# A change to a kernel

A Trainium2 kernel in raw Bass. Each change is traced through the code before it is run; then its result is given, and at the end why.

## The inputs

From the reference program:

~~~python
D_MODEL = 1024
BATCH = 1
SEQ = 512
DEPTH = 2
DEC_BATCH = 1
DEC_SEQ = 32
PAST_LEN = 512
CHUNK = 64
N_RET_HEADS = 4
RET_DK = 128
RET_DV = 256
RET_ROPE_THETA = 10000.0
N_DIFF_HEADS = 8
DIFF_HD = 64
DIFF_ROT = DIFF_HD // 4
ROPE_THETA = 500000.0
Q_BLOCK = 128
D_FF = 2816
CONV_W = 3
EPS = 1e-6
RET_QK = N_RET_HEADS * RET_DK
RET_V = N_RET_HEADS * RET_DV
DIFF_W = N_DIFF_HEADS * 2 * DIFF_HD
SPLITS = (RET_QK, RET_QK, RET_V, RET_V, DIFF_W, DIFF_W, DIFF_W, D_MODEL, D_MODEL)
IN_W = sum(SPLITS)
kernel_name = 'hybrid_retention_diffattn_streaming_step'
_drawn_inputs = setup_inputs
def setup_inputs(seed: int = 0) -> dict:
    key = jax.random.key(seed)
    ks = jax.random.split(key, 24)
    def nrm(k, shape, scale):
        return jax.random.normal(k, shape, jnp.float32) * scale
    return {
        'x_prompt': nrm(ks[0], (BATCH, SEQ, D_MODEL), 1.0),
        'x_sample': nrm(ks[1], (DEC_BATCH, DEC_SEQ, D_MODEL), 1.0),
        'cache_k': nrm(ks[2], (DEPTH, DEC_BATCH, PAST_LEN, N_DIFF_HEADS, 2 * DIFF_HD), 1.0),
        'cache_v': nrm(ks[3], (DEPTH, DEC_BATCH, PAST_LEN, N_DIFF_HEADS, 2 * DIFF_HD), 1.0),
        'state_ret': nrm(ks[4], (DEPTH, DEC_BATCH, N_RET_HEADS, RET_DK, RET_DV), 0.5),
        'state_conv': nrm(ks[5], (DEPTH, DEC_BATCH, CONV_W - 1, 2 * D_FF), 1.0),
        'norm1_g': 1.0 + nrm(ks[6], (DEPTH, D_MODEL), 0.05),
        'w_in': nrm(ks[7], (DEPTH, D_MODEL, IN_W), D_MODEL ** -0.5),
        'ret_norm_g': 1.0 + nrm(ks[8], (DEPTH, RET_DV), 0.05),
        'q_norm_g': 1.0 + nrm(ks[9], (DEPTH, DIFF_HD), 0.05),
        'k_norm_g': 1.0 + nrm(ks[10], (DEPTH, DIFF_HD), 0.05),
        'lambda_q1': nrm(ks[11], (DEPTH, DIFF_HD), 0.1),
        'lambda_k1': nrm(ks[12], (DEPTH, DIFF_HD), 0.1),
        'lambda_q2': nrm(ks[13], (DEPTH, DIFF_HD), 0.1),
        'lambda_k2': nrm(ks[14], (DEPTH, DIFF_HD), 0.1),
        'diff_norm_g': 1.0 + nrm(ks[15], (DEPTH, 2 * DIFF_HD), 0.05),
        'w_branch_a': nrm(ks[16], (DEPTH, RET_V, D_MODEL), RET_V ** -0.5),
        'w_branch_b': nrm(ks[17], (DEPTH, DIFF_W, D_MODEL), DIFF_W ** -0.5),
        'w_out': nrm(ks[18], (DEPTH, D_MODEL, D_MODEL), D_MODEL ** -0.5),
        'norm2_g': 1.0 + nrm(ks[19], (DEPTH, D_MODEL), 0.05),
        'w_up': nrm(ks[20], (DEPTH, D_MODEL, 2 * D_FF), D_MODEL ** -0.5),
        'conv_w': nrm(ks[21], (DEPTH, CONV_W, 2 * D_FF), CONV_W ** -0.5),
        'conv_b': nrm(ks[22], (DEPTH, 2 * D_FF), 0.02),
        'w_down': nrm(ks[23], (DEPTH, D_FF, D_MODEL), D_FF ** -0.5),
    }
def setup_inputs(seed=0):
    import zlib
    import numpy as np
    out = dict(_drawn_inputs(seed))
    spreads = {}
    factors = {'conv_b': 2.787}
    for name, (base, spread) in spreads.items():
        noise = np.random.default_rng([zlib.crc32(name.encode()), seed]).standard_normal(out[name].shape)
        drawn = base * np.exp(spread * noise) if base else spread * noise
        out[name] = __import__('jax').numpy.asarray(drawn.astype(out[name].dtype))
    for name, factor in factors.items():
        out[name] = (out[name] * factor).astype(out[name].dtype)
    return out
~~~

## The kernel

This version passes the check below. Parts that the changes do not touch are left out, as marked.

~~~python
from contextlib import ExitStack
import numpy as np
import concourse.bass as bass
from concourse import mybir
F32 = mybir.dt.float32
F32R = mybir.dt.float32r
ALU = mybir.AluOpType
ACT = mybir.ActivationFunctionType
AX = mybir.AxisListType.X
ds = bass.ds
P = 128
DEPTH = 2
D_MODEL = 1024
SEQ = 512
DEC = 32
PAST = 512
TOK = SEQ + DEC
HALF = TOK // 2
NT = SEQ // P
TILES = NT + 1
ROWS = [P] * NT + [DEC]
RET_HEADS, RET_DK, RET_DV = 4, 128, 256
# ... lines 23 to 28 left out
UC = 256
# ... lines 30 to 39 left out
def shape_tables():
    f = np.float32
    pos = np.zeros((P, TILES), f)
    for m in range(NT):
        pos[:, m] = m * P + np.arange(P)
    pos[:DEC, NT] = PAST + np.arange(DEC)
    def rope(half, theta):
        inv = (f(theta) ** (-np.arange(half, dtype=f) / f(half))).astype(f)
        ang = (pos[:, :, None] * inv).astype(f)
        return np.cos(ang).astype(f), np.sin(ang).astype(f)
    rc, rs = rope(RET_DK // 2, 10000.0)
# ... lines 51 to 70 stand in the diff
        self.keys = {}
# ... lines 72 to 111 left out
    def at(self, sem, key=None, k=None):
        if k is None:
            k = self.known.keys[(self.phase, sem, key)] if self.known else 1
        k = max(k, self.waited.get(sem, k))
        self.waited[sem] = k
        if self.known is None:
            return self.handles(sem), 1
        c = self.known
        if self.phase == "P":
            return self.handles(sem), k
        value = c.per.get("P", {}).get(sem, 0) + k
        if self.phase == "end":
            return self.handles(sem), value + DEPTH * c.layer(sem)
        value += c.start(self.phase).get(sem, 0)
        if c.layer(sem):
            value = self.layer * c.layer(sem) + value
        each = c.per.get(self.phase, {}).get(sem, 0)
        if self.index is not None and each:
            value = self.index * each + value
        return self.handles(sem), value
    def own(self):
        sem, k = self.last or (self.step, self.here.get(self.step, 0))
        return self.at(sem, k=k)
    def up(self, sem, key=None, n=1):
        self.here[sem] = self.here.get(sem, 0) + n
        if key is not None and self.first():
            assert (self.phase, sem, key) not in self.seen.keys, (self.phase, sem, key)
            self.seen.keys[(self.phase, sem, key)] = self.here[sem]
        if n == 1:
            self.last = (sem, self.here[sem])
        return self.handles(sem), n
# ... lines 143 to 148 left out
def program(nc, A, known):
# ... lines 150 to 152 left out
    with ctx:
# ... lines 154 to 157 left out
        def sb(name, shape, dt=F32, stack=ctx):
            return stack.enter_context(nc.sbuf_tensor(name, shape, dt))
# ... lines 160 to 165 left out
        sout = sq[:, 1, 0:2 * RET_DV].rearrange("p (b e) -> p b e", b=2)
# ... lines 167 to 174 left out
        hl1 = sb("hl1", [P, KC, 2, TOK], F32R)
        xs = sb("xs", [P, KC, DEC])
# ... lines 177 to 183 stand in the diff
            nonlocal at
            at += n
            return small[:, at - n:at]
        ident = take(P)
        rcos = take(TILES * 64).rearrange("p (m d) -> p m d", m=TILES)
# ... lines 189 to 196 stand in the diff
        vecs = par[:, :, 0:NVEC]
# ... lines 198 to 212 left out
        sTs_x = sb("sTs", [P, P])
        qx = sb("qx", [P, P])
        mix = ExitStack()
        mer = sb("mer", [P, KC, TOK], F32, mix)
# ... lines 217 to 224 stand in the diff
            qs = sb("qs", [P, 2, P], F32, s)
            kdT = sb("kdT", [P, 2, 2, SEQ], F32R, s)
# ... lines 227 to 236 left out
            sums = sb("sums", [P, 2, 2], F32, s)
# ... lines 238 to 254 stand in the diff
            tb = sb("tb", [P, KC, TOK], F32, s)
            with ExitStack() as s2:
                squares_of_dif = sb("squares_of_dif", [P, TILES, 512], F32, s2)
            hl2 = sb("hl2", [P, KC, 2, TOK], F32R, s)
# ... lines 259 to 261 left out
            up = sb("up", [P, 2, 2, GP + 2], F32, s)
# ... lines 263 to 276 left out
        def pv(bank, rows, n, off=0):
            return ps[0:rows, BANK[bank] + off:BANK[bank] + off + n]
# ... lines 279 to 313 left out
        def sync_program(S):
# ... lines 315 to 339 left out
            for l in S.layers():
                for phase, _ in ORDER:
                    for i in S.bodies(phase):
# ... lines 343 to 348 left out
                        if phase == "D":
# ... lines 350 to 359 left out
                            e.wait_ge(*S.at("dve_step", ("rope", "k")))
# ... lines 361 to 363 left out
                            e.wait_ge(*S.at("dve_free_s0", ("rest", "v")))
                            kv_store(S, e, l, i, "v", vd)
                        elif phase == "R":
                            for j, what in enumerate(us):
                                load_unit(phase, j, what)
                                if j == 1:
# ... lines 370 to 374 left out
                                    e.wait_ge(*S.at("dve_free_o", k=0))
# ... lines 376 to 383 stand in the diff
                            for j, what in enumerate(us):
                                load_unit(phase, j, what)
                        if phase == "G" and l == DEPTH - 1:
                            for n in range(1, 2 * KC):
                                if n % 2 or n == 2 * KC - 2:
                                    h = span(n % 2) if n >= 2 * KC - 2 else slice(0, TOK)
                                    e.wait_ge(*S.at(f"dve_free_{down_bank(n)}", ("x", n)))
                                    e.dma_start(A["y"][n // 2][:, h], x[:, n // 2, h]).then_inc(*S.up("y_out", n=16))
            e.wait_ge(*S.at("y_out", k=(KC + 1) * 16))
            e.wait_ge(*S.at("kv_out", k=0))
            e.wait_ge(*S.at("st_out0", k=0))
# ... lines 395 to 407 left out
            def power(n, key, at=0, sem="dve_step"):
# ... lines 409 to 478 left out
        def pe_program(S):
            e = S.e
            free = {}
            def acquire(bank, act=0, dve=0):
                if bank not in free:
                    free[bank] = {"act": 0, "dve": 0, "last": ("act", "dve")}
                b = free[bank]
                for who in b["last"]:
                    e.wait_ge(*S.at(f"{who}_free_{bank}", k=b[who]))
                b["last"] = tuple(w for w, n in (("act", act), ("dve", dve)) if n)
                b["act"] += act
                b["dve"] += dve
# ... lines 491 to 576 left out
            def feature_transposes(src, bank, key, act, dve):
                acquire(bank, act, dve)
                for m in range(TILES):
                    ins = e.transpose(pv(bank, P, P, m * P), src(m), ident)
                ins.then_inc(*S.up("s_ready", key))
# ... lines 582 to 587 left out
            for _ in S.layers():
# ... lines 589 to 606 left out
                for p in S.bodies("D"):
# ... lines 608 to 667 left out
                    def scores(n):
# ... lines 669 to 683 left out
                        else:
# ... lines 685 to 687 left out
                            st = qs[:, hh, :]
# ... lines 689 to 753 left out
                for _ in S.bodies("R"):
                    start()
                    tile[0] = 0
                    for hh in range(RET_HEADS):
# ... lines 758 to 761 left out
                        if hh:
                            for m in range(NT):
# ... lines 764 to 836 stand in the diff
# ... lines 837 to 923 left out
                for _ in S.bodies("F"):
# ... lines 925 to 934 stand in the diff
# ... lines 935 to 945 left out
        def act_program(S):
# ... lines 947 to 1008 left out
            for l in S.layers():
# ... lines 1010 to 1169 left out
                for _ in S.bodies("R"):
# ... lines 1171 to 1176 left out
                    def scale_ret(hh, m):
# ... lines 1178 to 1180 left out
                        e.activation(v, v, ACT.Copy, scale=rsr[0:r, m:m + 1]).then_inc(
                            *S.up("act_step", key=("oret", hh) if m == NT else None))
                    for hh in range(RET_HEADS):
                        for u in range(3):
                            if hh == 0 and u == 0:
                                continue
                            for m in TILE_ORDER:
                                bank = "to"[hh > 0] if u == 1 and m == NT else f"mm{t % 2}"
# ... lines 1189 to 1196 stand in the diff
                                    e.wait_ge(*S.at("dve_free_t", ("os", hh - 1)))
                                    e.wait_ge(*S.at("dve_free_" + "to"[hh > 0], ("rest", hh, 1)))
                                key = (("rk", "vr", "gr")[u], hh, m)
# ... lines 1200 to 1202 left out
                                if m < NT:
                                    e.wait_ge(*S.at("mm_ready", ("N", j, m)))
                                    if u == 2:
# ... lines 1206 to 1215 stand in the diff
                                else:
                                    rest_copy(bank, ("N", j, m), prev, scaled=u < 2)
                                    prev = (f"dve_free_{bank}", ("rest", hh, u)) if u < 2 else ("dve_step", ("rest", hh, u))
                                    sample_bank = bank
                                if u == 2 and m == 1:
                                    e.wait_ge(*S.at(f"dve_free_{sample_bank}", ("gsum", hh)))
# ... lines 1222 to 1225 left out
                                if u == 0 and m < NT:
                                    scale_ret(hh - 1, m)
# ... lines 1228 to 1253 stand in the diff
                    for m in range(TILES):
                        scale_ret(RET_HEADS - 1, m)
# ... lines 1256 to 1412 left out
        def squares(S, e, hh, ib):
            r = ROWS[ib]
            bank = "to"[ib % 2]
            key = ("o", hh, ib) if ib < NT else ("os", hh)
            e.wait_ge(*S.at(f"dve_free_{bank}", key))
            e.wait_ge(*S.own())
            e.activation(ret_squares[0:r, :], pv(bank, r, RET_DV), ACT.Square, accum_out=ssr[0:r, ib, hh:hh + 1]).then_inc(
                *S.up(f"act_free_{bank}", key))
        def dve_program(S):
            e = S.e
            def mean(n, width, key, at=0, sums=None, sem="dve_step"):
# ... lines 1424 to 1487 left out
                e.tensor_tensor(v[:, 0:2, :], v[:, 0:2, :], v[:, 2:4, :], ALU.mult).then_inc(*S.up("dve_step"))
                e.wait_ge(*S.own())
                e.tensor_reduce(lam_sum[:, 2 * l:2 * l + 2], v[:, 0:2, :], AX, ALU.add).then_inc(*S.up("lam_ready"))
            for l in S.layers():
# ... lines 1492 to 1509 left out
                    e.tensor_tensor(lam[:, l:l + 1], lam[:, l:l + 1], lamc[:, l:l + 1], ALU.subtract).then_inc(*S.up("dve_step"))
# ... lines 1511 to 1513 left out
                    e.tensor_copy(sgn[DEC:2 * DEC, l:l + 1], lam[0:DEC, l:l + 1]).then_inc(*S.up("dve_step"))
                    e.wait_ge(*S.own())
                    e.tensor_tensor(gd[:, l:l + 1], vecs[:, l, 18:19], lamc[:, 2 + l:3 + l], ALU.mult).then_inc(*S.up("dve_step"))
# ... lines 1517 to 1521 left out
                    e.tensor_scalar(hr[:, :], rs1[:, :], 0.5, None, ALU.mult).then_inc(*S.up("dve_step"))
# ... lines 1523 to 1529 left out
                        ins.then_inc(*(S.up("dve_step") if g else S.up(sem, key)))
                for p in S.bodies("D"):
# ... lines 1532 to 1545 left out
                    def qk_apply(buf, name, v):
# ... lines 1547 to 1554 left out
                        t1, t2 = (rt[:, k, :].rearrange("p (m h d) -> p m h d", m=TILES, h=4) for k in (0, 1))
                        e.wait_ge(*S.own())
                        e.tensor_tensor(t1, x2, s, ALU.mult).then_inc(*S.up("dve_step"))
                        e.wait_ge(*S.own())
                        e.tensor_tensor(t2, x1, s, ALU.mult).then_inc(*S.up("dve_step"))
                        e.wait_ge(*S.own())
                        e.tensor_tensor(x1, x1, c, ALU.mult).then_inc(*S.up("dve_step"))
                        e.wait_ge(*S.own())
                        e.tensor_tensor(x2, x2, c, ALU.mult).then_inc(*S.up("dve_step"))
                        e.wait_ge(*S.own())
                        e.tensor_tensor(x1, x1, t1, ALU.subtract).then_inc(*S.up("dve_step"))
                        e.wait_ge(*S.own())
                        e.tensor_tensor(x2, x2, t2, ALU.add).then_inc(*S.up("dve_step", key=("rope", name)))
# ... lines 1568 to 1657 left out
                for _ in S.bodies("R"):
                    e.wait_ge(*S.at("act_free_o", k=0))
                    sum_of_sample(2 * 4 - 1, "osum_done", "osum")
                    for hh in range(RET_HEADS):
                        head = hh
# ... lines 1663 to 1666 left out
                        else:
                            for m in (2, 3):
                                e.wait_ge(*S.at(f"act_free_mm{(t0 + m + 1) % 2}", ("rk", hh, m)))
                        if hh:
                            e.wait_ge(*S.at("t_ready", ("os", hh - 1)))
# ... lines 1672 to 1679 stand in the diff
                            e.scalar_tensor_tensor(out=vrh[:, 1, m, :], in0=pv(bank, P, UC), scalar=rs1[:, m:m + 1],
                                                   in1=vrh[:, 0, m, :].bitcast(F32), op0=ALU.mult, op1=ALU.subtract).then_inc(
                                *S.up(f"dve_free_{bank}", ("vr", hh, m)))
                        if hh:
                            e.wait_ge(*S.at("s_ready", ("snew", hh - 1)))
                        e.wait_ge(*S.own())
                        e.tensor_tensor(t1, x2, s, ALU.mult).then_inc(*S.up("dve_step"))
                        e.wait_ge(*S.own())
                        e.tensor_tensor(t2, x1, s, ALU.mult).then_inc(*S.up("dve_step"))
                        e.wait_ge(*S.own())
                        e.tensor_tensor(x1, x1, c, ALU.mult).then_inc(*S.up("dve_step"))
                        value_lo(0)
                        e.wait_ge(*S.own())
                        e.tensor_tensor(x2, x2, c, ALU.mult).then_inc(*S.up("dve_step"))
                        value_lo(1)
                        e.wait_ge(*S.own())
# ... lines 1696 to 1716 stand in the diff
                            e.wait_ge(*S.own())
# ... lines 1718 to 1738 stand in the diff
                            key = ("o", hh, ib) if ib < NT else ("os", hh)
                            e.wait_ge(*S.at(f"{'to'[ib % 2]}_ready", key))
                            e.wait_ge(*S.own())
                            g = oret[0:r, 2 * head:2 * head + 2, ib, :]
                            e.tensor_tensor(g, pv(bank, r, RET_DV).rearrange("p (t d) -> p t d", t=2), g, ALU.mult).then_inc(
                                *S.up(f"dve_free_{bank}", key))
                        bank = f"mm{(t0 + 9) % 2}"
                        e.wait_ge(*S.at(f"act_free_{bank}", ("rest", "N", 3 * hh + 1, 4)))
                        for g in (2, 3):
                            e.wait_ge(*S.own())
                            e.tensor_tensor(rest[:, :], ps[g * DEC:(g + 1) * DEC, BANK[bank]:BANK[bank] + UC], rest[:, :], ALU.add).then_inc(
                                *S.up("dve_step"))
                        e.wait_ge(*S.own())
# ... lines 1752 to 1778 stand in the diff
                        e.wait_ge(*S.own())
                        g = oret[0:DEC, 2 * hh:2 * hh + 2, NT, :]
                        e.scalar_tensor_tensor(out=g, in0=g, scalar=1.0, in1=rest[:, 0:UC].rearrange("p (t d) -> p t d", t=2),
                                               op0=ALU.add, op1=ALU.mult).then_inc(
                            *S.up("dve_step", key=("rest", hh, 2)))
                        gated(NT)
                        e.wait_ge(*S.at("s_ready", ("snew", hh)))
                        e.wait_ge(*S.at("sin_in", ("s", hh)))
# ... lines 1787 to 1794 stand in the diff
                        e.wait_ge(*S.own())
                        e.tensor_scalar(msr[:, :], ssr[:, :, head], 1.0 / RET_DV, EPS,
                                        ALU.mult, ALU.add).then_inc(*S.up("dve_step", key=("ms", "ret", hh)))
                        e.wait_ge(*S.at("pool_step", ("rstd", "ret", hh)))
                        e.tensor_tensor(rsr[:, :], rsr[:, :], rs1[:, :], ALU.mult).then_inc(*S.up("dve_step", key=("rsr", hh)))
                for _ in S.bodies("M"):
                    e.wait_ge(*S.at("act_free_o", k=0))
                    e.wait_ge(*S.at("act_free_t", k=0))
                    def sums_of_dif(q):
                        e.wait_ge(*S.at("act_step", ("sqd", q)))
                        e.wait_ge(*S.own())
                        e.tensor_reduce(ss[:, q * 20:q * 20 + 20], squares_of_dif[:, :, :].rearrange("p m (h d) -> p (m h) d", h=4), AX, ALU.add).then_inc(
# ... lines 1807 to 1906 left out
                def feed_forward(phase):
# ... lines 1908 to 1930 left out
                    def gated(j):
                        e.wait_ge(*S.at("act_step", ("th", j)))
                        e.wait_ge(*S.own())
                        e.scalar_tensor_tensor(out=th[:, :], in0=th[:, :], scalar=1.0, in1=ca[:, 1, :],
                                               op0=ALU.add, op1=ALU.mult).then_inc(*S.up("dve_step"))
# ... lines 1936 to 2018 left out
_INS = ["cache_v", "state_ret"]
# ... lines 2020 to 2024 left out
def lay_out(inputs):
    arrays = {n: np.ascontiguousarray(inputs[n]) for n in _INS}
# ... lines 2027 to 2062 left out
    vectors = [inputs[n] for n in ("norm1_g", "norm2_g", "ret_norm_g", "diff_norm_g")] + [inputs["norm1_g"][::-1]]
# ... lines 2064 to 2070 stand in the diff
    from concourse.bass_utils import run_bass_kernel_spmd
    arrays = lay_out(inputs)
# ... lines 2073 to 2083 left out
~~~

## The check

Each version is built for the chip and then run in the instruction-level simulator with its race detector on. The run must end, and the outputs must be finite and agree with the reference within bounds. A version can fail by a data race, a semaphore race, a deadlock, NaN or inf, wrong values, a read of memory that it has not written, or a refusal by the build. The simulator fills memory that was never written with NaN and refuses most reads of bytes that still belong to an earlier tile.

## Change 1, to the kernel above

~~~diff
--- before.py
+++ after.py
@@ -51,20 +51,20 @@
     dc, dsn = rope(DIFF_ROT // 2, 500000.0)
     log_g = np.log1p(-np.exp2(-5.0 - np.arange(RET_HEADS, dtype=f))).astype(f)
     ks = f(RET_DK ** -0.5)
-    rel = np.arange(SEQ, dtype=f)[None, :] - np.arange(P, dtype=f)[:, None]
-    decay = np.where(rel[:, None, :] >= 0, np.exp(log_g[None, :, None] * np.maximum(rel, 0)[:, None, :]), 0) * ks
-    zeta = np.zeros((P, TILES, RET_HEADS), f)
+    causal = (np.arange(P)[None, :] >= np.arange(P)[:, None]).astype(f)
+    zeta = np.zeros((P, TILES, 2, RET_HEADS), f)
     for m in range(NT):
-        zeta[:, m] = np.exp(log_g * (SEQ - 1.0 - pos[:, m:m + 1])) * ks
-    zeta[:DEC, NT] = np.exp(log_g * (DEC - 1.0 - np.arange(DEC, dtype=f)[:, None])) * ks
-    xi = np.exp(log_g[:, None] * (np.arange(DEC, dtype=f) + 1.0))
+        zeta[:, m, 0] = np.exp(log_g * (pos[:, m:m + 1] - (SEQ - 1.0)))
+        zeta[:, m, 1] = np.exp(log_g * (SEQ - 1.0 - pos[:, m:m + 1])) * ks
+    zeta[:DEC, NT, 0] = np.exp(log_g * (np.arange(DEC, dtype=f)[:, None] - (DEC - 1.0)))
+    zeta[:DEC, NT, 1] = np.exp(log_g * (DEC - 1.0 - np.arange(DEC, dtype=f)[:, None])) * ks
     lam = [0.8 - 0.6 * np.exp(-0.3 * l) for l in range(DEPTH)]
     small = np.concatenate([
         np.eye(P, dtype=f), rc.reshape(P, -1), rs.reshape(P, -1), dc.reshape(P, -1), dsn.reshape(P, -1),
-        zeta.reshape(P, -1), np.broadcast_to(xi.reshape(1, -1), (P, RET_HEADS * DEC)),
+        zeta.reshape(P, -1), causal,
         np.broadcast_to(np.exp(log_g * f(DEC))[None], (P, RET_HEADS)),
         np.broadcast_to(np.array([[lam[0], lam[1], 1 - lam[0], 1 - lam[1]]]), (P, 4))], axis=1)
-    return small.astype(f), np.ascontiguousarray(decay.astype(f).reshape(P, RET_HEADS * SEQ))
+    return np.ascontiguousarray(small.astype(f))
 class Counts:
     def __init__(self):
         self.per = {}
@@ -177,7 +177,7 @@
         whi = sb("whi", [P, 2, UNIT], F32R)
         wlo = sb("wlo", [P, 2, UNIT], F32R)
         raw = sb("raw", [P, 2, UNIT])
-        nsmall = P + 2 * TILES * 64 + 2 * TILES * 8 + TILES * 4 + 4 * DEC + 4 + 4
+        nsmall = P + 2 * TILES * 64 + 2 * TILES * 8 + TILES * 8 + P + 4 + 4
         small = sb("small", [P, nsmall])
         at = 0
         def take(n):
@@ -189,8 +189,8 @@
         rsin = take(TILES * 64).rearrange("p (m d) -> p m d", m=TILES)
         dcos = take(TILES * 8).rearrange("p (m d) -> p m d", m=TILES)
         dsin = take(TILES * 8).rearrange("p (m d) -> p m d", m=TILES)
-        zeta = take(TILES * 4).rearrange("p (m h) -> p m h", m=TILES)
-        xi = take(4 * DEC).rearrange("p (h i) -> p h i", h=4)
+        zeta = take(TILES * 8).rearrange("p (m v h) -> p m v h", m=TILES, v=2)
+        causal = take(P)
         g32 = take(4)
         lamc = take(4)
         par = sb("par", [P, DEPTH, NVEC + 12 * FT + 2 * DIFF_HD])
@@ -217,8 +217,7 @@
         base = ExitStack()
         with ExitStack() as s:
             rawq = sb("rawq", [P, TILES, UC], F32, s)
-        sT_hi = sb("sT_hi", [P, NT * UC], F32R, base)
-        rk_sample = sb("rk_sample", [P, UC], F32, base)
+        sb("rk_space", [P, TILES, UC], F32, base)
         rk = rawq
         with ExitStack() as s:
             qdT = sb("qdT", [P, 2, 2, SEQ], F32R, s)
@@ -238,17 +237,16 @@
             rinv = sb("rinv", [P, 4, 3], F32, s)
         osum = rt[0:DEC, 0, 0:HW]
         with ExitStack() as s:
-            with ExitStack() as s2:
-                sT_raw = sb("sT_raw", [P, 1280], F32, s2)
-                kz_raw = sb("kz_raw", [P, TILES, RET_DK], F32, s2)
-            sT = sb("sT", [P, 1280], F32R, s)
-            kz = sb("kz", [P, TILES, RET_DK], F32R, s)
+            zq = sb("zq", [P, TILES, 2, RET_DK], F32, s)
+            sT_raw = sb("sT_raw", [P, NT, P], F32, s)
+            sT = sb("sT", [P, 2, NT, P], F32R, s)
+            kz = sb("kz", [P, NT, RET_DK], F32R, s)
+            past = sb("past", [P, 2, NT - 1, RET_DV], F32R, s)
+            state_sum = sb("state_sum", [P, RET_DV], F32, s)
             vrh = sb("vrh", [P, 2, NT, UC], F32R, s)
-            sT_hi2 = sb("sT_hi2", [P, 2 * P], F32R, s)
             qrT = sb("qrT", [P, 2, TOK], F32R, s)
             krT = sb("krT", [P, TILES * P], F32R, s)
             kzh = sb("kzh", [P, NT, RET_DK], F32R, s)
-            decay = sb("decay", [P, SEQ], F32, s)
             oret = sb("oret", [P, KC, TILES, P], F32, s)
         base.close()
         with ExitStack() as s:
@@ -376,8 +374,7 @@
                                     e.wait_ge(*S.at("act_free_o", k=0))
                                 if j % 3 == 1 and j < 11:
                                     h = j // 3
-                                    e.wait_ge(*(S.at("dve_free_s1", ("snew", h - 1)) if h else S.at("dve_free_s1", k=0)))
-                                    e.dma_start(decay[:, :], A["tab_decay"][:, h * SEQ:(h + 1) * SEQ]).then_inc(*S.up("decay_in", ("d", h), n=16))
+                                    e.wait_ge(*(S.at("dve_free_s0", ("snew", h - 1)) if h else S.at("dve_free_s0", k=0)))
                                     e.dma_start(sin[:, :], A["state_ret"][ds(l, 1), 0, h:h + 1]
                                                 .rearrange("a h d e -> d (a h e)")).then_inc(*S.up("sin_in", ("s", h), n=16))
                         else:
@@ -764,73 +761,69 @@
                                 n_tile(u, m, hl1, act=1)
                         for m in range(NT):
                             n_tile(u + 1, m, hl1, act=1, dve=1)
-                        e.wait_ge(*S.at("dve_step", ("rope", hh)))
+                        e.wait_ge(*S.at("dve_step", ("zq", hh)))
                         for v in range(2):
-                            feature_transposes(lambda m: rk[:, m, v * P:(v + 1) * P], f"s{v}", ("qk", hh, v), 1, 1)
+                            feature_transposes(lambda m: zq[:, m, v, :], f"s{v}", ("qk", hh, v), 1, 1)
                         def key_part(b):
                             return krT if b == 0 else krT_lo
-                        def rscores(jb):
-                            n = SEQ - jb * P
-                            if jb == 0:
-                                e.wait_ge(*S.at("act_free_s1", ("qk", hh, 1)))
-                                e.wait_ge(*S.at("dve_free_s1", ("qk", hh, 1)))
-                                acquire("s0", dve=2)
-                            if jb == 2:
-                                acquire("s1", dve=2)
-                            bank = "s0" if jb < 2 else "s1"
-                            for i, (a, b) in enumerate(((0, 0), (1, 0), (0, 1))):
-                                ins = e.matmul(pv(bank, P, n, (jb % 2) * 512), key_part(b)[:, jb * P:(jb + 1) * P], qrT[:, a, jb * P:SEQ],
-                                               start=(i == 0), stop=(i == 2))
-                            ins.then_inc(*S.up("s_ready", ("ret", hh, jb)))
+                        def block_scores():
+                            e.wait_ge(*S.at("act_free_s1", ("qk", hh, 1)))
+                            e.wait_ge(*S.at("dve_free_s1", ("qk", hh, 1)))
+                            acquire("s0", dve=2)
+                            for b in range(NT):
+                                tokens = slice(b * P, (b + 1) * P)
+                                for i, (q, k) in enumerate(((0, 0), (1, 0), (0, 1))):
+                                    ins = e.matmul(pv("s0", P, P, b * P), key_part(k)[:, tokens], qrT[:, q, tokens], start=(i == 0), stop=(i == 2))
+                            ins.then_inc(*S.up("s_ready", ("ret", hh)))
+                            for i, (q, k) in enumerate(((0, 0), (1, 0), (0, 1))):
+                                ins = e.matmul(pv("s0b", P, DEC), key_part(k)[:, SEQ:SEQ + P], qrT[:, q, SEQ:TOK], start=(i == 0), stop=(i == 2))
+                            ins.then_inc(*S.up("s_ready", ("rets", hh)))
+                        def state(m):
+                            bank = PART_BANKS[m % 2]
+                            acquire(bank, dve=1)
+                            if m == 0:
+                                e.wait_ge(*S.at("dve_free_mm0", ("vr", hh, 2)))
+                                e.wait_ge(*S.at("dve_free_mm1", ("vr", hh, 3)))
+                                e.wait_ge(*S.at("dve_step", ("kz_lo", hh)))
+                            for i, (z, v) in enumerate(((kzh, 0), (kzh, 1), (kz, 0))):
+                                ins = e.matmul(pv(bank, P, RET_DV), z[:, m, :], vrh[:, v, m, :], start=(i == 0), stop=(i == 2))
+                            ins.then_inc(*S.up("s_ready", ("part", hh, m)))
                         def outs(ib):
                             bank = "to"[ib % 2]
                             acquire(bank, act=1, dve=1)
-                            e.wait_ge(*S.at("dve_step", ("sT_lo", hh, ib)))
+                            e.wait_ge(*S.at("dve_step", ("sT_lo", hh)))
                             if hh == 0 and ib == 1:
                                 e.wait_ge(*S.at("osum_done", "osum"))
-                            if ib == 0:
-                                e.wait_ge(*S.at("dve_free_mm0", ("vr", hh, 2)))
-                                e.wait_ge(*S.at("dve_free_mm1", ("vr", hh, 3)))
-                            for jb in range(ib + 1):
-                                o = SOFF[jb] + (ib - jb) * P
-                                hi = sT_hi_part(jb)[:, (ib - jb) * P:(ib - jb + 1) * P]
-                                for i, (s, v) in enumerate(((hi, 0), (hi, 1), (sT[:, o:o + P], 0))):
-                                    ins = e.matmul(pv(bank, P, RET_DV), s, vrh[:, v, jb, :],
-                                                   start=(jb == 0 and i == 0), stop=(jb == ib and i == 2))
+                            for i, (a, v) in enumerate(((0, 0), (0, 1), (1, 0))):
+                                ins = e.matmul(pv(bank, P, RET_DV), sT[:, a, ib, :], vrh[:, v, ib, :], start=(i == 0), stop=(ib == 0 and i == 2))
+                            if ib:
+                                e.wait_ge(*S.at("dve_step", ("past_lo", hh, ib - 1)))
+                                for i, (a, v) in enumerate(((0, 0), (0, 1), (1, 0))):
+                                    ins = e.matmul(pv(bank, P, RET_DV), qrT[:, a, ib * P:(ib + 1) * P], past[:, v, ib - 1, :], start=False, stop=(i == 2))
                             ins.then_inc(*S.up(("t_ready", "o_ready")[ib % 2], ("o", hh, ib)))
                         j = u + 2
                         n_tile(j, 4, hl1, act=1, dve=1)
                         n_tile(j, 0, hl1, dve=1, act=1)
-                        rscores(0)
-                        rscores(1)
+                        block_scores()
+                        state(0)
                         n_tile(j, 1, hl1, dve=1, act=1)
-                        rscores(2)
-                        rscores(3)
+                        state(1)
+                        outs(0)
                         n_tile(j, 2, hl1, dve=1, act=1)
-                        outs(0)
+                        state(2)
                         outs(1)
-                        acquire("s0", dve=1)
-                        for i, (a, b) in enumerate(((0, 0), (1, 0), (0, 1))):
-                            ins = e.matmul(pv("s0", P, DEC), key_part(b)[:, SEQ:SEQ + P], qrT[:, a, SEQ:TOK], start=(i == 0), stop=(i == 2))
-                        ins.then_inc(*S.up("s_ready", ("rets", hh)))
                         n_tile(j, 3, hl1, dve=1, act=1)
+                        state(3)
                         outs(2)
                         outs(3)
-                        acquire("s0", act=1)
-                        e.wait_ge(*S.at("dve_step", ("kz_lo", hh)))
-                        for m in range(NT):
-                            for i, (z, v) in enumerate(((kzh, 0), (kzh, 1), (kz, 0))):
-                                ins = e.matmul(pv("s0", P, RET_DV), z[:, m, :], vrh[:, v, m, :], start=(m == 0 and i == 0),
-                                               stop=(m == NT - 1 and i == 2))
-                        ins.then_inc(*S.up("s_ready", ("sfin", hh)))
+                        acquire("s0", dve=1)
+                        e.matmul(pv("s0", P, RET_DV), zq[:, NT, 1, :], rk[:, NT, :], start=True, stop=True).then_inc(
+                            *S.up("s_ready", ("snew", hh)))
                         acquire("t", act=1, dve=1)
                         e.wait_ge(*S.at("sin_in", ("s", hh)))
                         e.matmul(pv("t", P, RET_DV), sTs_x[:, :], rk[:, NT, :], start=True, stop=False)
                         e.matmul(pv("t", P, RET_DV), qx[:, :], sin[:, :], start=False, stop=True).then_inc(
                             *S.up("t_ready", ("os", hh)))
-                        acquire("s1", dve=1)
-                        e.matmul(pv("s1", P, RET_DV), kz_raw[:, NT, :], rk[:, NT, :], start=True, stop=True).then_inc(
-                            *S.up("s_ready", ("snew", hh)))
                 for _ in S.bodies("M"):
                     start()
                     tile[0] = 0
@@ -925,10 +918,7 @@
                     feed_forward("F")
                 for _ in S.bodies("G"):
                     feed_forward("G")
-        SOFF = [0, 512, 896, 1152]
-        def sT_hi_part(jb):
-            n = SEQ - jb * P
-            return sT_hi2[:, 0:n] if jb == 2 else sT_hi[:, (0, 512, 0, 896)[jb]:(0, 512, 0, 896)[jb] + n]
+        PART_BANKS = ("s1", "s1b")
         FILL = ([("g", t, c) for t in range(4) for c in range(KC)] + [("s", 0, KC - 1)]
                 + [("q", t, c) for t in range(NT) for c in range(KC)])
         FILL_FIRST = 18
@@ -1189,8 +1179,7 @@
                                 t += int(bank not in ("t", "o"))
                                 j = 3 * hh + u - 1
                                 if m == NT and hh and u == 0:
-                                    e.wait_ge(*S.at("dve_step", ("kz", hh - 1)))
-                                    e.wait_ge(*S.at("s_ready", ("qk", hh - 1, 1)))
+                                    e.wait_ge(*S.at("dve_step", ("zq", hh - 1)))
                                 if m == NT and hh and u == 1:
                                     e.wait_ge(*S.at("s_ready", ("snew", hh - 1)))
                                 if m == NT and hh and u == 2:
@@ -1206,10 +1195,12 @@
                                         e.wait_ge(*S.own())
                                         e.activation(oret[:, 2 * hh:2 * hh + 2, m, :], pv(bank, P, UC).rearrange("p (t d) -> p t d", t=2), ACT.Tanh,
                                                      scale=hr[:, m:m + 1]).then_inc(*S.up(f"act_free_{bank}", key))
-                                        for jb in ((0, 1), (2, 3), (), ())[m]:
-                                            o, n = SOFF[jb], SEQ - jb * P
-                                            e.wait_ge(*S.at(("dve_free_s0", "dve_free_s1")[jb // 2], ("sT", hh, jb)))
-                                            e.activation(sT_hi_part(jb), sT_raw[:, o:o + n], ACT.Copy).then_inc(*S.up("act_step", key=("sT", hh, jb)))
+                                        if m == 0:
+                                            e.wait_ge(*S.at("dve_free_s0", ("sT", hh)))
+                                            e.activation(sT[:, 0, :, :], sT_raw[:, :, :], ACT.Copy).then_inc(*S.up("act_step", key=("sT", hh)))
+                                        if m < NT - 1:
+                                            e.wait_ge(*S.at(f"dve_free_{PART_BANKS[m % 2]}", ("part", hh, m)))
+                                            e.activation(past[:, 0, m, :], state_sum[:, :], ACT.Copy).then_inc(*S.up("act_step", key=("past", hh, m)))
                                     else:
                                         e.activation((rk[:, m, :], vrh[:, 0, m, :])[u], pv(bank, P, UC), ACT.Copy, scale=rs1[:, m:m + 1]).then_inc(
                                             *S.up(f"act_free_{bank}", key))
@@ -1228,26 +1219,20 @@
                                     if m == NT - 1:
                                         scale_ret(hh - 1, NT)
                                 if u == 2 and m in (2, 3):
-                                    for ib in ((0, 1) if m == 2 else (2, 3)):
-                                        squares(S, e, hh, ib)
+                                    squares(S, e, hh, m - 2)
                             if u == 1:
                                 for v, dst in ((0, qrT[:, 0, :]), (1, krT[:, :])):
                                     e.wait_ge(*S.at("s_ready", ("qk", hh, v)))
                                     e.wait_ge(*S.own())
                                     e.activation(dst, pv(f"s{v}", P, (TOK, TILES * P)[v]), ACT.Copy).then_inc(
                                         *S.up(f"act_free_s{v}", ("qk", hh, v)))
-                                e.wait_ge(*S.at("dve_step", ("kz", hh)))
-                                e.activation(kzh[:, :, :], kz_raw[:, 0:NT, :], ACT.Copy).then_inc(*S.up("act_step", key=("kzh", hh)))
-                        e.wait_ge(*S.at("s_ready", ("sfin", hh)))
-                        if hh:
-                            e.wait_ge(*S.at("st_out0", ("st", hh - 1)))
-                        else:
-                            e.wait_ge(*S.at("st_out0", k=0))
-                        e.wait_ge(*S.own())
-                        e.activation(sout[:, 0, :], pv("s0", P, RET_DV), ACT.Copy).then_inc(*S.up("act_free_s0", ("sfin", hh)))
+                                e.wait_ge(*S.at("dve_step", ("zq", hh)))
+                                e.activation(kzh[:, :, :], zq[:, 0:NT, 1, :], ACT.Copy).then_inc(*S.up("act_step", key=("kzh", hh)))
+                        squares(S, e, hh, 2)
+                        squares(S, e, hh, 3)
                         squares(S, e, hh, NT)
-                        for b, (name, w, key) in enumerate((("state_ret_prompt", "act_free_s0", ("sfin", hh)),
-                                                            ("state_ret_sample", "dve_free_s1", ("snew", hh)))):
+                        for b, (name, w, key) in enumerate((("state_ret_prompt", "dve_free_s1b", ("part", hh, NT - 1)),
+                                                            ("state_ret_sample", "dve_free_s0", ("snew", hh)))):
                             e.wait_ge(*S.at(w, key))
                             e.dma_start(A[name][ds(l, 1), 0, hh:hh + 1].rearrange("a h d e -> d (a h e)"),
                                         sout[:, b, :]).then_inc(*S.up(f"st_out{b}", ("st", hh), n=16))
@@ -1672,8 +1657,8 @@
                         rv = rk[:, :, :].rearrange("p m (v d) -> p m v d", v=2)
                         x1, x2 = rv[:, :, :, 0:64], rv[:, :, :, 64:128]
                         c, s = (t.unsqueeze(2).broadcast_to([P, TILES, 2, 64]) for t in (rcos, rsin))
-                        t1 = sT_raw[:, 0:TILES * 128].rearrange("p (m v d) -> p m v d", m=TILES, v=2)
-                        t2 = kz_raw[:, :, :].rearrange("p m (v d) -> p m v d", v=2)
+                        t1, t2 = (zq[:, :, :, :].rearrange("p m v d -> p (m v d)")[:, k * TILES * P:(k + 1) * TILES * P].rearrange(
+                            "p (m v d) -> p m v d", m=TILES, v=2) for k in range(2))
                         def value_lo(m):
                             bank = f"mm{(t0 + 5 + m) % 2}"
                             e.wait_ge(*S.at(f"act_free_{bank}", ("vr", hh, m)))
@@ -1696,21 +1681,26 @@
                         e.tensor_tensor(x1, x1, t1, ALU.subtract).then_inc(*S.up("dve_step"))
                         e.wait_ge(*S.own())
                         e.tensor_tensor(x2, x2, t2, ALU.add).then_inc(*S.up("dve_step", key=("rope", hh)))
+                        e.wait_ge(*S.own())
+                        e.tensor_tensor(zq[:, :, :, :], rk[:, :, :].rearrange("p m (v d) -> p m v d", v=2),
+                                        zeta[:, :, :, head:head + 1].broadcast_to([P, TILES, 2, P]), ALU.mult).then_inc(
+                            *S.up("dve_step", key=("zq", hh)))
                         value_lo(2)
-                        e.wait_ge(*S.own())
-                        e.tensor_tensor(kz_raw[:, :, :], rk[:, :, P:2 * P], zeta[:, :, head:head + 1].broadcast_to([P, TILES, P]), ALU.mult).then_inc(
-                            *S.up("dve_step", key=("kz", hh)))
                         value_lo(3)
                         e.wait_ge(*S.at("s_ready", ("qk", hh, 1)))
                         sample_sum(rk[0:DEC, NT, :], "to"[hh > 0], ("N", 3 * hh, 4), hh, 1)
                         e.wait_ge(*S.at("act_free_s0", ("qk", hh, 0)))
                         e.wait_ge(*S.own())
-                        e.tensor_tensor(qx[:, 0:DEC], pv("s0", P, DEC, SEQ), xi[:, head, :], ALU.mult).then_inc(
+                        e.tensor_scalar(qx[:, 0:DEC], pv("s0", P, DEC, SEQ), g32[:, head:head + 1], None, ALU.mult).then_inc(
                             *S.up("dve_step", key=("qx0", hh)))
                         for v, hi_part, lo_part in ((0, qrT[:, 0, :], qrT[:, 1, :]), (1, krT[:, :], krT_lo[:, :])):
                             e.wait_ge(*S.at(f"act_free_s{v}", ("qk", hh, v)))
                             e.tensor_tensor(lo_part, pv(f"s{v}", P, (TOK, TILES * P)[v]), hi_part.bitcast(F32), ALU.subtract).then_inc(
                                 *S.up(f"dve_free_s{v}", ("qk", hh, v)))
+                        e.wait_ge(*S.at("act_step", ("kzh", hh)))
+                        e.wait_ge(*S.own())
+                        e.tensor_tensor(kz[:, :, :], zq[:, 0:NT, 1, :], kzh[:, :, :].bitcast(F32), ALU.subtract).then_inc(
+                            *S.up("dve_step", key=("kz_lo", hh)))
                         def gate(m):
                             bank = f"mm{(t0 + 10 + m) % 2}"
                             e.wait_ge(*S.at(f"act_free_{bank}", ("gr", hh, m)))
@@ -1718,21 +1708,36 @@
                             g = oret[:, 2 * hh:2 * hh + 2, m, :]
                             e.scalar_tensor_tensor(out=g, in0=g, scalar=1.0, in1=pv(bank, P, UC).rearrange("p (t d) -> p t d", t=2),
                                                    op0=ALU.add, op1=ALU.mult).then_inc(*S.up(f"dve_free_{bank}", ("gr", hh, m)))
-                        def decayed_lo(jb):
-                            o, n = SOFF[jb], SEQ - jb * P
-                            e.wait_ge(*S.at("act_step", ("sT", hh, jb)))
-                            e.wait_ge(*S.own())
-                            e.tensor_tensor(sT[:, o:o + n], sT_raw[:, o:o + n], sT_hi_part(jb).bitcast(F32), ALU.subtract).then_inc(
-                                *S.up("dve_step", key=("sT_lo", hh, jb)))
-                        def decayed(jb):
-                            n = SEQ - jb * P
-                            bank = ("s0", "s1")[jb // 2]
-                            e.wait_ge(*S.at("s_ready", ("ret", hh, jb)))
-                            if jb == 0:
-                                e.wait_ge(*S.at("decay_in", ("d", hh)))
-                            e.wait_ge(*S.own())
-                            e.tensor_tensor(sT_raw[:, SOFF[jb]:SOFF[jb] + n], pv(bank, P, n, (jb % 2) * 512), decay[:, 0:n], ALU.mult).then_inc(
-                                *S.up(f"dve_free_{bank}", ("sT", hh, jb)))
+                        def masked():
+                            e.wait_ge(*S.at("s_ready", ("ret", hh)))
+                            e.wait_ge(*S.own())
+                            e.tensor_tensor(sT_raw[:, :, :], pv("s0", P, SEQ).rearrange("p (b i) -> p b i", b=NT),
+                                            causal.unsqueeze(1).broadcast_to([P, NT, P]), ALU.mult).then_inc(*S.up("dve_free_s0", ("sT", hh)))
+                            e.wait_ge(*S.at("s_ready", ("rets", hh)))
+                            e.wait_ge(*S.own())
+                            e.tensor_tensor(sTs_x[0:DEC, 0:DEC], pv("s0b", DEC, DEC), causal[0:DEC, 0:DEC], ALU.mult).then_inc(
+                                *S.up("dve_free_s0", ("sTs", hh)))
+                        def masked_lo():
+                            e.wait_ge(*S.at("act_step", ("sT", hh)))
+                            e.wait_ge(*S.own())
+                            e.tensor_tensor(sT[:, 1, :, :], sT_raw[:, :, :], sT[:, 0, :, :].bitcast(F32), ALU.subtract).then_inc(
+                                *S.up("dve_step", key=("sT_lo", hh)))
+                        def part_sum(m):
+                            bank = PART_BANKS[m % 2]
+                            e.wait_ge(*S.at("s_ready", ("part", hh, m)))
+                            if m == NT - 1:
+                                e.wait_ge(*(S.at("st_out0", ("st", hh - 1)) if hh else S.at("st_out0", k=0)))
+                            e.wait_ge(*S.own())
+                            if m == 0:
+                                ins = e.tensor_copy(state_sum[:, :], pv(bank, P, RET_DV))
+                            else:
+                                ins = e.tensor_tensor(sout[:, 0, :] if m == NT - 1 else state_sum[:, :], pv(bank, P, RET_DV), state_sum[:, :], ALU.add)
+                            ins.then_inc(*S.up(f"dve_free_{bank}", ("part", hh, m)))
+                        def part_lo(m):
+                            e.wait_ge(*S.at("act_step", ("past", hh, m)))
+                            e.wait_ge(*S.own())
+                            e.tensor_tensor(past[:, 1, m, :], state_sum[:, :], past[:, 0, m, :].bitcast(F32), ALU.subtract).then_inc(
+                                *S.up("dve_step", key=("past_lo", hh, m)))
                         def gated(ib):
                             bank = "to"[ib % 2]
                             r = ROWS[ib]
@@ -1752,27 +1757,20 @@
                         e.tensor_tensor(rest[:, 0:UC], pv(bank, DEC, UC), rest[:, 0:UC], ALU.add).then_inc(
                             *S.up(f"dve_free_{bank}", ("gsum", hh)))
                         gate(0)
-                        decayed(0)
-                        decayed(1)
-                        decayed_lo(0)
-                        decayed_lo(1)
+                        masked()
+                        part_sum(0)
+                        masked_lo()
+                        part_lo(0)
                         gate(1)
-                        decayed(2)
-                        decayed(3)
-                        decayed_lo(2)
-                        decayed_lo(3)
+                        part_sum(1)
+                        gated(0)
+                        part_lo(1)
                         gate(2)
-                        gated(0)
+                        part_sum(2)
                         gated(1)
-                        e.wait_ge(*S.at("s_ready", ("rets", hh)))
-                        e.wait_ge(*S.own())
-                        e.tensor_tensor(sTs_x[0:DEC, 0:DEC], pv("s0", DEC, DEC), decay[0:DEC, 0:DEC], ALU.mult).then_inc(
-                            *S.up("dve_free_s0", ("sTs", hh)))
-                        e.wait_ge(*S.at("act_step", ("kzh", hh)))
-                        e.wait_ge(*S.own())
-                        e.tensor_tensor(kz[:, 0:NT, :], kz_raw[:, 0:NT, :], kzh[:, :, :].bitcast(F32), ALU.subtract).then_inc(
-                            *S.up("dve_step", key=("kz_lo", hh)))
+                        part_lo(2)
                         gate(3)
+                        part_sum(3)
                         gated(2)
                         gated(3)
                         e.wait_ge(*S.at("act_step", ("gs", hh)))
@@ -1787,8 +1785,8 @@
                         e.wait_ge(*(S.at("st_out1", ("st", hh - 1)) if hh else S.at("st_out1", k=0)))
                         e.wait_ge(*S.own())
                         e.scalar_tensor_tensor(out=sout[:, 1, :], in0=sin[:, :], scalar=g32[:, head:head + 1],
-                                               in1=pv("s1", P, RET_DV), op0=ALU.mult, op1=ALU.add).then_inc(
-                            *S.up("dve_free_s1", ("snew", hh)))
+                                               in1=pv("s0", P, RET_DV), op0=ALU.mult, op1=ALU.add).then_inc(
+                            *S.up("dve_free_s0", ("snew", hh)))
                         if hh + 1 < RET_HEADS:
                             sample_sum(rk[0:DEC, NT, :], f"mm{(t0 + 14) % 2}", ("N", 3 * hh + 2, 4), hh + 1, 0)
                         e.wait_ge(*S.at("act_free_t", ("os", hh)))
@@ -2064,7 +2062,7 @@
     arrays["params"] = np.ascontiguousarray(
         np.concatenate([columns(a) for a in vectors + conv] + [copies("q_norm_g", "k_norm_g")], axis=2))
     arrays["lambdas"] = np.ascontiguousarray(copies("lambda_q1", "lambda_q2", "lambda_k1", "lambda_k2"))
-    arrays["tab_small"], arrays["tab_decay"] = shape_tables()
+    arrays["tab_small"] = shape_tables()
     return arrays
 def kernel(**inputs):
     import concourse.bacc as _bacc
~~~

### Trace

1. The hunks in order.
- Tables: `decay` and `xi` go; `zeta` gains a q/k axis; `causal` is added; `nsmall` and `take` follow.
- SBUF: `rk_space` replaces `sT_hi` and `rk_sample`. New tensors are `zq`, `past`, `state_sum`; `sT_raw`, `sT`, `kz` are reshaped.
- Sync: the decay load goes; the `sin` load waits on `dve_free_s0`.
- PE: transposes read `zq`; `block_scores` writes `s0` and `s0b`; `state(m)` writes `s1` and `s1b`; `outs` reads `past`; `snew` moves to `s0`.
- ACT: the keys `rope` and `kz` give way to `zq`; copies into `sT[:, 0]` and `past[:, 0]`; `squares` reordered; new store waits.
- DVE: `t1`, `t2` alias `zq`; `masked`, `part_sum`, `part_lo`; `sout[:, 0]` is now written by DVE.
- Host: one table.

2. Arithmetic. With g the head's decay, q is scaled by g^(i-511) and k by g^(511-j)·ks, so the product is g^(i-j)·ks. For head 0, ln g = -0.03175, and g^-511 = e^16.2, about 1.1e7, which is finite. The hi/lo split keeps relative error, and the scale cancels in each product. `past[m]` sums kz·v over blocks 0..m, and q·past gives g^(i-j). The sample uses g^(i-31)·g^32 = g^(i+1), the old `xi`. Column count: zeta 40, causal 128, in the order of `take`. The values agree.

3. Aliases. Does dropping `rk_sample` expose `rk`? `rk_space` is 5·256·4 = 5120 bytes per partition, the size of `rawq`; the old pair was 4096 + 1024. `zq` holds 1280 floats and `t1`, `t2` take 640 each. R-phase growth, in bytes: new 5120+2048+4096+2048+6144+1024 = 20480; old 5120+2560+1024+2048 = 10752 (raw tensors aliased). The growth is 9728; the other allocations are left out, so no total can be formed. `BANK` is left out too, so the existence of `s0b` and `s1b` is not printed. The old code used offset 512 in both `s0` and `s1`, so each spans two banks.

4. Reuse of `zq` in the next head. DVE writes `t1` after `e.wait_ge(*S.at("s_ready", ("snew", hh - 1)))`. The Trainium skill, "PSUM — Partial Sum Buffer", states that matmuls complete in program order, so the transposes and the `snew` read of `zq[:, NT, 1, :]` are finished. ACT's `kzh` read is covered by DVE's wait on ("kzh", hh). That closes it.

5. Bank `s1b` on trip hh = 0. The qk transposes write 640 columns from `s1`, so the sample tile lands in the second bank. `acquire("s1b")` tracks only `dve_free_s1b`. Is `state(1)` ordered after the readers? `block_scores` waits on `act_free_s1` and `dve_free_s1` for ("qk", hh, 1) first, so yes. In reverse, head hh+1's transposes acquire `s1`, which covers ("part", hh, 2) but not `part_sum(3)`. PE waits on ("zq", hh+1), issued by DVE after `part_sum(3)` through a chain of `own()` waits. Ordered. The first `acquire("s1b")` waits on `act_free_s1b` with k=0; other users of that semaphore are left out.

6. Bank `s0`. `masked` reads `s0` while PE may write `s0b`, a different bank. Four groups share `s0`, each finished before the next `start`, so clearing bits harms nothing. `acquire("s0", dve=2)` matches increments "sT" and "sTs"; the `snew` acquire waits for both. `dve_free_s0` gets 4 increments per head (qk, sT, sTs, snew) against acquires of 1+2+1.

7. `state_sum`. DVE `part_sum(0)` writes it and increments `dve_free_s1`; ACT waits on that key and copies; `part_lo(0)` waits on ("past", hh, 0) and reads. `part_sum(1)` follows `gate(1)`, with `own()` in each, so it comes after ACT's read and `part_lo(0)`. Trips 1 and 2 repeat this. In `part_sum`, `own()` refers to the preceding `gate`, which itself waited on the earlier instruction. One PSUM input only, which is legal.

8. `past` and `sT` across heads. ACT writes `past[:, 0, 0]` of head hh+1 after DVE's part_sum, which follows PE's `state(0)` and hence `outs(3)` of hh. `sT[:, 0]` likewise, through "ret". ACT's read of `sT_raw` is covered by `masked_lo`.

9. Deadlock check, head 0, u = 2.
- ACT: tanh 0, copy sT, copy past 0, tanh 1, copy past 1, a wait on "gsum", tanh 2, past 2, squares 0, tanh 3, squares 1.
- `squares(0)` waits on `dve_free_t` ("o", hh, 0), from `gated(0)`, which needs `outs(0)`; that needs `sT_lo` and the bank `t`, last used by earlier sample work. All earlier.
- `outs(1)` needs `past_lo` 0, issued before `gate(1)`.
- `state(2)` acquires `s1` after `part_sum(0)`; `state(0)` needs `kz_lo`, now issued before `gate(0)`, needing ACT's `kzh` at the end of u = 1.
- `outs(2)` acquires `t`, needing ACT squares 0, which follows past 2 and so `part_sum(2)`, after `gate(2)` and `state(2)`, both issued earlier. It needs `past_lo` 1, earlier as well.
- `outs(3)` acquires `o`, needing squares 1, after tanh 3, whose tile precedes `state(3)`. `past_lo` 2 comes before `gate(3)`.
- The final `acquire("t")` needs squares 2, available.
No cycle appears. `part_sum(3)` waits on the previous head's store, issued at the end of ACT's head hh-1.

10. Removed waits.
- `sTs_x`: PE read it after `acquire("s0", act=1)` waited on "sTs". Now the `snew` acquire precedes the `t` matmul and carries that wait. The next head's write follows "rets".
- `qx0` precedes the `dve_free_s0` qk increment in DVE order; `sT_lo` chains by `own()` after it. The lo subtractions carry no `own()`, yet `kz_lo` waits on the last one, and later `own()` steps on `dve_step` exceed the qx0 count.
- `krT_lo`: its definition is left out, so any alias with reshaped tensors cannot be traced.
- ACT overwrites `rk[:, m, :]` for m < NT after ("zq", hh-1), the last reader of those tiles. The dropped transpose wait is unneeded, since transposes now read `zq`.
- `vr` waits moved to `state(0)`, which precedes `outs(0)`.

11. Bank `s0` read collisions. `qx` and ACT's qk copy are ordered by `act_free_s0`. `state(0)` into `s1` follows the qk waits. The `snew` matmul takes `zq[:, NT, 1, :]` over 128 partitions; rows 32 and up have zeta 0, and the whole of `zq` is written by the multiply. `sout[:, 0]` aliases `sq`; `part_sum(3)` comes late in head 0, chained after ACT steps of phase R, and the store waits on `dve_free_s1b` ("part", hh, 3), as m = 3 maps to `s1b`.

12. Weighing. No printed line gives a race, cycle or wrong value. The remaining risks are the 9728 bytes of SBUF growth, the unseen `BANK` entries, and first writes into `zq` over phase-D aliases. The riskiest new access is the next head's transposes over `s1b` against `part_sum(3)`, closed by `e.wait_ge(*S.at("dve_step", ("zq", hh)))`. The version is expected to pass.

Verdict before the run: it passes the check (chance of passing: 66 in 100).

### Result

The version passed the check. It also gave the right result on a Trainium2 chip.

## Why change 1 passed

A near version read memory that it had not written, or went out of bounds:

~~~text
RuntimeError: Attempt to read data for sbuf tensor rk (id: 41) accessed memory that's potentially conflicting with
  - rawq (line 159, 
~~~

From that version to this one (the hunks that bear on the fault; 8 others are left out):

~~~diff
--- before.py
+++ after.py
@@ -218,5 +218,6 @@
         with ExitStack() as s:
             rawq = sb("rawq", [P, TILES, UC], F32, s)
-        rk = sb("rk", [P, TILES, UC], F32, base)
+        sb("rk_space", [P, TILES, UC], F32, base)
+        rk = rawq
         with ExitStack() as s:
             qdT = sb("qdT", [P, 2, 2, SEQ], F32R, s)
~~~

The easiest place to break was the first read of `rk` after the SBUF layout was redone. The near version declared `rk = sb("rk", [P, TILES, UC], F32, base)` right after the scope of `rawq` closed, so it took the same 5·256·4 = 5120 bytes per partition under a new name. The message reports a read of tensor `rk` over memory "potentially conflicting with" `rawq`. The deciding rule comes from the check and the message: most reads of bytes that still belong to an earlier tensor are refused.

The message does not name the instruction. The likely reader is the rope step, which reads `rk[:, :, :]` over all 128 partitions and 5 tiles. The printed sample write, `sample_sum(rk[0:DEC, NT, :], ...)`, covers 32 rows. Head 0 also skips ACT's `u == 0` copies, so its q/k likely arrive under the name `rawq`; those lines are left out.

This version keeps `rk = rawq`, the line that also protected the kernel before the change. `sb("rk_space", [P, TILES, UC], F32, base)` holds the 5120 bytes, so the later tensors such as `zq` are not placed on them. Reader and writer share one name. The chip run also gave the right result; no chip run of the near version is shown.

The trace in hindsight. The forecast was right. Step 3 decided it: `rk_space` is 5120 bytes, equal to `rawq` and to the old 4096 + 1024. It checked only the reserved size and did not say that `rk = rawq` keeps reads under the writer's name. Step 12 named `s1b` as the riskiest access, not `rk`.

Step 3 counts the growth rightly: "old 5120+2560+1024+2048 = 10752" omits `kzh` because both versions have it, giving 20480 − 10752 = 9728. Step 1 lists the change from the key `rope` to `zq` under ACT; the line that changed, `e.wait_ge(*S.at("dve_step", ("rope", hh)))`, is PE's wait before the transposes. Step 7's remark that `own()` refers to the preceding `gate` holds for `part_sum` 1 to 3; `part_sum(0)` follows `masked()`. Neither slip affects the verdict.

Steps 3, 5, 10 and 11 rested on left-out lines (`BANK`, `act_free_s1b`, `krT_lo`, `sq`). The pass settles that the space fits, that `s0b` and `s1b` exist, and that the simulator found no fault in writes to `zq`.

To carry over. When a change reshuffles SBUF tensors that alias through closed scopes, check for each name who writes all the bytes it reads. Most reads under a new name of bytes last written as `rawq` are refused, while `rk = rawq` with a placeholder of equal size keeps both the name and the space.
